# A change to a kernel

A Trainium2 kernel in raw Bass for eight cores. Each change is traced through the code before it is run; then its result is given, and at the end why.

## The inputs

From the reference program:

~~~python
D_MODEL = 1024
BATCH = 8
SEQ = 2048
DEPTH = 1
DEC_BATCH = 16
DEC_SEQ = 16
PAST_LEN = 4096
CHUNK = 64
WINDOW = 128
WIN_CHUNKS = WINDOW // CHUNK
N_HEADS = 16
N_KV_HEADS = 4
HEAD_DIM = 64
GROUP_REP = N_HEADS // N_KV_HEADS
ATTN_WIDTH = N_HEADS * HEAD_DIM
KV_WIDTH = N_KV_HEADS * HEAD_DIM
POOL_WINDOWS = (2, 4, 8, 16)
N_POOL_GROUPS = len(POOL_WINDOWS)
POOL_WIDTH = D_MODEL
POOL_GROUP = POOL_WIDTH // N_POOL_GROUPS
POOL_HIST = max(POOL_WINDOWS) - 1
N_BUCKETS = 32
MAX_DISTANCE = 128
EPS = 1e-6
NEG_INF = -1e30
SPLIT_SIZES = (ATTN_WIDTH, KV_WIDTH, KV_WIDTH, ATTN_WIDTH, POOL_WIDTH, POOL_WIDTH, D_MODEL, D_MODEL)
IN_WIDTH = sum(SPLIT_SIZES)
def setup_inputs(seed: int = 0) -> dict:
    key = jax.random.key(seed)
    ks = jax.random.split(key, 16)
    def nrm(k, shape, scale):
        return jax.random.normal(k, shape, jnp.float32) * scale
    return {
        "x_prompt": nrm(ks[0], (BATCH, SEQ, D_MODEL), 1.0),
        "x_sample": nrm(ks[1], (DEC_BATCH, DEC_SEQ, D_MODEL), 1.0),
        "state_attn_k": nrm(ks[2], (DEPTH, DEC_BATCH, WINDOW, N_KV_HEADS, HEAD_DIM), 1.0),
        "state_attn_v": nrm(ks[3], (DEPTH, DEC_BATCH, WINDOW, N_KV_HEADS, HEAD_DIM), 1.0),
        "state_pool": nrm(ks[4], (DEPTH, DEC_BATCH, POOL_HIST, POOL_WIDTH), 1.0),
        "norm_gain": 1.0 + nrm(ks[5], (DEPTH, D_MODEL), 0.1),
        "w_in": nrm(ks[6], (DEPTH, D_MODEL, IN_WIDTH), D_MODEL ** -0.5),
        "q_norm_gain": 1.0 + nrm(ks[7], (DEPTH, HEAD_DIM), 0.1),
        "k_norm_gain": 1.0 + nrm(ks[8], (DEPTH, HEAD_DIM), 0.1),
        "attn_sinks": nrm(ks[9], (DEPTH, N_HEADS), 1.0),
        "rel_bias": nrm(ks[10], (N_BUCKETS, N_HEADS), 0.5),
        "pool_w": nrm(ks[11], (DEPTH, N_POOL_GROUPS, POOL_GROUP, POOL_GROUP), POOL_GROUP ** -0.5),
        "pool_scale": 1.0 + nrm(ks[12], (DEPTH, POOL_WIDTH), 0.1),
        "w_attn_br": nrm(ks[13], (DEPTH, ATTN_WIDTH, D_MODEL), ATTN_WIDTH ** -0.5),
        "w_pool_br": nrm(ks[14], (DEPTH, POOL_WIDTH, D_MODEL), POOL_WIDTH ** -0.5),
        "w_out": nrm(ks[15], (DEPTH, D_MODEL, D_MODEL), D_MODEL ** -0.5),
    }
~~~

## The kernel

This version passes the check below. Parts that the changes do not touch are left out, as marked.

~~~python
from contextlib import ExitStack
import math
import numpy as np
import concourse.bass as bass
import concourse.mybir as mybir
from concourse.bass_utils import run_bass_kernel_spmd
F32 = mybir.dt.float32
BF16 = mybir.dt.bfloat16
ALU = mybir.AluOpType
AF = mybir.ActivationFunctionType
NCORES = 8
SEQ = 2048
D = 1024
NT = SEQ // 128
NTOK = SEQ + 32
NCH = 5
# ... lines 17 to 31 stand in the diff
    return slice(t * 128, min((t + 1) * 128, NTOK))
class Banks:
    def __init__(self):
        self.n = [0] * 8
        self.i = 0
    def rot(self, lo, n):
        self.i += 1
        return self.use(lo + self.i % n)
    def use(self, b):
        self.n[b] += 1
        return (b, self.n[b])
def plan():
    bk = Banks()
    out = []
# ... lines 46 to 94 stand in the diff
        for c in range(NCH):
            gate("pg", i, c)
    def pool_parts(lo, n):
        its = [(lo + k, GORDER[(lo + k) // NCH], (lo + k) % NCH) for k in range(n)]
# ... lines 99 to 116 left out
        return kind in ("pu", "pool")
# ... lines 118 to 120 left out
    for kind, a in pool_parts(0, NG_GATES * NCH):
# ... lines 122 to 161 left out
    first = list(pool_parts(NG_GATES * NCH, (4 - NG_GATES) * NCH))
# ... lines 163 to 206 left out
    for c in range(EARLY, NCH):
        final(c)
    return out
def build_program():
    nc = bass.Bass("TRN2", target_bir_lowering=False, dynamic_dma_scratch_size=2048)
    def din(name, shape):
# ... lines 213 to 231 stand in the diff
    svn = dout("svn", [2, 16, 256])
    sko = dout("sko", [2, 112, 256])
    svo = dout("svo", [2, 112, 256])
    po = dout("po", [128, 8, 3, 15])
    scr = nc.dram_tensor("scr", [16, 128 * 384], F32, kind="Internal").ap()
    steps = plan()
    with ExitStack() as es:
        def sb(name, shape, dt):
            return es.enter_context(nc.sbuf_tensor(name, shape, dt))
        def sem(name):
            return es.enter_context(nc.semaphore(name))
        hT = sb("hT", [128, 8, NTOK], BF16)
        qm = sb("qm", [128, 8, NTOK], BF16)
        ga = sb("ga", [128, 8, NTOK], BF16)
# ... lines 246 to 261 stand in the diff
        arena = sb("arena", [128, AT + PL], F32)
        off = [0]
        def carve(n_f32):
# ... lines 265 to 267 left out
        kT = carve(2080).bitcast(BF16).rearrange("p (b n) -> p b n", b=2)
# ... lines 269 to 277 left out
        U = carve(2784).rearrange("p (i j c) -> p i j c", i=3, j=2)
# ... lines 279 to 284 left out
        xr1 = [arena[:, AT + 4992:AT + 4992 + CH], pwf[:, 0:CH], pwf[:, CH:2 * CH], xrx[:, 0, :], xrx[:, 1, :]]
        xr = arena[:, 0:6 * 4 * CH].rearrange("p (i j c) -> p i j c", i=6, j=4)
        mo = 6 * 4 * CH
# ... lines 288 to 315 stand in the diff
        y1_sent = [sem("y1_sent%d" % i) for i in range(5)]
        pw_in = sem("pw_in")
# ... lines 318 to 332 stand in the diff
        vo_done = sem("vo_done")
        kv_sent = sem("kv_sent")
        s_sent = sem("s_sent")
# ... lines 336 to 357 left out
        at = {}
        for kind, a, banks, blocks in steps:
            at[(kind,) + a] = banks
        def full(key, i=-1):
            b, u = at[key][i]
            return filled[b], u
        def gone(key, i=-1):
            b, u = at[key][i]
            return emptied[b], u
        order, final_step = [], {}
        for si, (kind, a, banks, blocks) in enumerate(steps):
            for blk in blocks:
                if blk not in final_step:
                    order.append(blk)
                final_step[blk] = si
        number = {blk: i for i, blk in enumerate(order)}
# ... lines 374 to 380 stand in the diff
        last_pool = [("pool",) + a for kind, a, banks, blocks in steps if kind == "pool"][-1]
        sums_at, n_sums = {}, 0
        for kind, a, banks, blocks in steps:
            if kind == "pre":
# ... lines 385 to 387 left out
        for kind, a, banks, blocks in steps:
# ... lines 389 to 393 left out
        def item_shape(t, sq):
            return (t * 128, 128) if t < NT else (SEQ + 16 * sq, 16)
        def key_tile(t, sq, kb, kt, hf):
            h = slice(hf * 64, (hf + 1) * 64)
            g = slice((2 * kb + hf) * 64, (2 * kb + hf + 1) * 64)
            if t < NT:
                s = t - 1 + kt
                return kT[h, kb, s * 128:(s + 1) * 128], vv[:, s, g], 128
# ... lines 402 to 430 stand in the diff
                    e.dma_start(out=hist, in_=hist_in).then_inc(hist_sem, 16)
                    e.wait_ge(s_sent, 16)
                    for i, (c0, hh) in enumerate(((255, 0), (255, 1), (127, 0), (127, 1))):
# ... lines 434 to 438 left out
                    e.wait_ge(kf_done, 2)
                    e.dma_start(out=kn, in_=kf).then_inc(kv_sent, 16)
                    e.wait_ge(vo_done, 3)
                    e.dma_start(out=pv, in_=vo[:, 0, :]).then_inc(kv_sent, 16)
                    for bq in range(2):
                        e.dma_start(out=svn[bq], in_=vo[0:16, 1 + bq, :]).then_inc(kv_sent, 16)
                elif kind == "early":
# ... lines 446 to 448 left out
                    e.wait_ge(*full(last_pool))
# ... lines 450 to 460 left out
                elif kind == "fin":
                    c, jb = a
                    i = 2 * c + jb // 4
                    dst = yT[i, :, (jb % 4) * CH:(jb % 4 + 1) * CH]
                    e.wait_ge(*gone(("fin", c, jb)))
                    if c < EARLY:
                        n = early_fins.index(a)
                        e.dma_start(out=dst, in_=xr1[n % 5]).then_inc(y1_sent[n % 5], 16)
# ... lines 469 to 471 left out
                    else:
                        e.dma_start(out=dst, in_=xr[:, i - 4, jb % 4, :]).then_inc(y_sent, 16)
# ... lines 474 to 478 left out
            e.wait_ge(o_state, 16 * 4)
        @block.gpsimd
        def _(e):
# ... lines 482 to 495 stand in the diff
            e.dma_start(out=kTst, in_=skT).then_inc(st_in, 16)
            e.dma_start(out=vst, in_=sv.rearrange("s t c -> t s c")).then_inc(st_in, 16)
            ns = 0
            n_m = 0
            for si, (kind, a, banks, blocks) in enumerate(steps):
                for i in loads_at.get(si, ()):
# ... lines 502 to 508 stand in the diff
                    Ui, A, B = U[:, it % 3, :, :], A_, B_
                    if it == 0:
                        e.wait_ge(inv_in, 16)
                        e.wait_ge(hist_sem, 16)
                    e.wait_ge(*gone(("pu", it, g, 0, c)))
                    e.wait_ge(*gone(("pu", it, g, 1, c)))
                    if c == NCH - 1:
                        e.tensor_copy(out=Ui[:, :, 400:464].rearrange("p j (s x) -> p j s x", s=2)[:, :, :, 0:16], in_=hist[:, b0:b0 + 2, :, :]).then_inc(tail_in, 1)
                        e.wait_ge(tail_in, it // NCH + 1)
# ... lines 518 to 527 left out
                    if w >= 4:
                        e.tensor_tensor(out=B[:, :, 4:L], in0=A[:, :, 4:L], in1=A[:, :, 2:L - 2], op=ALU.add).then_inc(sums, 1)
# ... lines 530 to 534 left out
                    if w >= 16:
                        e.wait_ge(sums, ns)
                        e.tensor_tensor(out=B[:, :, 16:L], in0=A[:, :, 16:L], in1=A[:, :, 8:L - 8], op=ALU.add).then_inc(sums, 1)
                        ns += 1
                    if c == 0:
                        F = A if g in (0, 2) else B
                        e.wait_ge(sums, ns)
                        e.tensor_tensor(out=F[:, :, 16:32], in0=F[:, :, 16:32], in1=invc[:, b0:b0 + 2, :], op=ALU.mult).then_inc(sums, 1)
                        ns += 1
                elif kind == "br1" and a[2] == 1:
                    jb, c, _ = a
                    e.wait_ge(*gone(("br1",) + a))
                    e.tensor_tensor(out=mT[:, jb, cols(c)], in0=tt[:, n_m % 2, 0, :], in1=tt[:, n_m % 2, 1, :], op=ALU.add).then_inc(mTd, 1)
                    n_m += 1
                elif kind == "br":
                    jb, c = a
                    e.wait_ge(*gone(("br", jb, c)))
                    e.tensor_tensor(out=mT[:, jb, cols(c)], in0=tt[:, n_m % 2, 0, :], in1=tt[:, n_m % 2, 1, :], op=ALU.add).then_inc(mTd, 1)
                    n_m += 1
# ... lines 554 to 575 stand in the diff
                    e.activation(out=S_sb, in_=pb[b][0:16, 0:384], func=AF.Copy).then_inc(emptied[b], 1)
                    e.wait_ge(par_in, 16)
                    e.activation(out=esink[:, 0, :], in_=sink_t, func=AF.Exp).then_inc(esink_done, 1)
                elif kind == "qa":
                    b, u = banks[0]
# ... lines 581 to 603 stand in the diff
                        e.wait_ge(parts, 7)
                    dst = (ga if typ == "ag" else gp)[:, i, cols(c)]
                    e.activation(out=dst, in_=pb[b][:, 0:CH], func=AF.Silu).then_inc(emptied[b], 1)
                elif kind == "bias":
                    for i, (ab, hh) in enumerate(((0, 0), (0, 1), (1, 0), (1, 1))):
                        e.wait_ge(toe, 16 * 4)
                        e.activation(out=E[:, ab, hh * 8:(hh + 1) * 8, :].rearrange("p h q -> p (h q)"), in_=est[:, i, :], func=AF.Exp).then_inc(e_exp, 1)
                elif kind == "sc":
                    t, sq, kb, kt = a
# ... lines 613 to 620 left out
                    e.activation(out=praw[0:nk, n % 2, :, 0:4 * nq], in_=pb01[0:nk, :, 0:4 * nq], func=AF.Exp, scale=0.125).then_inc(sc_gone, 1)
                elif kind == "norm":
                    t, sq, kb = a
# ... lines 624 to 655 left out
                elif kind == "gm1":
                    jb, c, w = a
                    b, u = banks[0]
                    if jb == 0 and c == 0 and w == 0:
# ... lines 660 to 662 left out
                        e.wait_ge(*full(last_pool))
                    if jb:
                        e.wait_ge(th_done, jb)
                    e.wait_ge(filled[b], u)
                    e.activation(out=z1[:, 2 * c + w, :], in_=pb[b][:, 0:CH], func=AF.Exp, scale=-1.0).then_inc(emptied[b], 1)
                elif kind == "gm":
# ... lines 669 to 671 left out
                    for w in range(2):
                        b, u = banks[w]
                        e.wait_ge(filled[b], u)
                        if n_m >= 2:
                            e.wait_ge(*gone(("br",) + merges[2 * 8 + n_m - 2], w))
                        e.activation(out=th[:, n_m % 2, w, :], in_=pb[b][:, 0:CH], func=AF.Tanh, scale=0.5).then_inc(emptied[b], 1)
                    n_m += 1
        @block.vector
# ... lines 680 to 701 stand in the diff
                    b, u = banks[0]
                    e.wait_ge(filled[b], u)
                    if t >= NT - 1:
                        e.tensor_copy(out=vo[0:n, n_vo, :], in_=pb[b][0:n, 0:256]).then_inc(vo_done, 1)
# ... lines 706 to 722 stand in the diff
                    e.tensor_copy(out=eparts[:, 0, :], in_=esink[:, 0, :]).then_inc(parts, 1)
                    e.wait_ge(parts, 1)
                    e.tensor_tensor(out=esink[:, 1, :], in0=esink[:, 0, :], in1=eparts[:, 0, :], op=ALU.subtract).then_inc(parts, 1)
                    e.wait_ge(parts, 2)
                    e.tensor_copy(out=eparts[:, 1, :], in_=esink[:, 1, :]).then_inc(parts, 1)
                    e.wait_ge(parts, 3)
                    e.tensor_tensor(out=esink[:, 2, :], in0=esink[:, 1, :], in1=eparts[:, 1, :], op=ALU.subtract).then_inc(parts, 1)
                    e.wait_ge(parts, 4)
                    e.tensor_scalar_mul(out=esink[:, 3, :], in0=eparts[:, 0, :], scalar1=emask[:, 0:1]).then_inc(parts, 1)
                    e.wait_ge(parts, 5)
                    e.scalar_tensor_tensor(out=esink[:, 4, :], in0=eparts[:, 1, :], scalar=emask[:, 1:2], in1=esink[:, 3, :], op0=ALU.mult, op1=ALU.add).then_inc(parts, 1)
                    e.wait_ge(parts, 6)
                    e.scalar_tensor_tensor(out=esr[:, :, :, :].rearrange("p b f r -> p (b f r)"), in0=esink[:, 2, :], scalar=emask[:, 2:3], in1=esink[:, 4, :], op0=ALU.mult, op1=ALU.add).then_inc(parts, 1)
# ... lines 736 to 740 left out
                elif kind == "sc":
                    t, sq, kb, kt = a
# ... lines 743 to 751 left out
                elif kind == "norm":
                    t, sq, kb = a
# ... lines 754 to 776 left out
                elif kind == "mix":
                    it, g, c = a
                    w = 2 << g
                    F = A_ if g in (0, 2) else B_
# ... lines 781 to 785 left out
                    ins = e.scalar_tensor_tensor(out=mixed[:, it % 2, :, 0:n], in0=F[:, :, 16:16 + n], scalar=1.0 / w, in1=U[:, it % 3, :, 16:16 + n], op0=ALU.mult, op1=ALU.subtract)
                    if c == NCH - 1:
                        for j in range(2):
                            ins = e.scalar_tensor_tensor(out=mixed[:, it % 2, j, 384:416].rearrange("p (s x) -> p s x", s=2),
# ... lines 790 to 792 left out
                elif kind == "pool":
                    it, g, c = a
                    for ob in range(2):
                        b, u = banks[ob]
                        blk = 2 * g + ob
# ... lines 798 to 809 left out
                elif kind == "br":
                    jb, c = a
                    for w in range(2):
# ... lines 813 to 817 left out
                        e.scalar_tensor_tensor(out=tt[:, n_m % 2, w, :], in0=th[:, n_m % 2, w, :], scalar=1.0, in1=pb[b][:, 0:CH], op0=ALU.add, op1=ALU.mult).then_inc(emptied[b], 1)
                    n_m += 1
                elif kind == "fin":
                    c, jb = a
                    b, u = banks[0]
                    e.wait_ge(filled[b], u)
# ... lines 824 to 831 left out
                    e.scalar_tensor_tensor(out=xs_, in0=pb[b][:, 0:CH], scalar=1.0 if c < EARLY else 0.5, in1=xs_, op0=ALU.mult, op1=ALU.add).then_inc(emptied[b], 1)
        @block.tensor
        def _(e):
            ready = set()
            def weights(blocks):
                for blk in blocks:
# ... lines 838 to 899 stand in the diff
                        wv = ring[:, number[("v", kc // 4, 0)] % RING, (kc % 4) * 256:(kc % 4 + 1) * 256]
                        ins = e.matmul(pb[b][0:n, 0:256], lhsT=hT[:, kc, t0:t0 + n], rhs=wv, start=(kc == 0), stop=(kc == 7))
                    ins.then_inc(filled[b], 1)
# ... lines 903 to 908 stand in the diff
                    q0, nq = item_shape(t, sq)
                    if t == 0 and kb == 0:
                        e.wait_ge(*gone(("qa",) + units[-1]))
                        e.wait_ge(*gone(("v", NT, 1)))
                    if t == NT:
                        e.wait_ge(st_in, 32)
                    n = n_score[a]
                    if n == 1:
                        for b, u in banks:
                            e.wait_ge(emptied[b], u)
                    else:
                        e.wait_ge(sc_gone, n - 1)
                    for hf in range(2):
                        kk, v_, nk = key_tile(t, sq, kb, kt, hf)
                        ins = e.matmul(pb[hf][0:nk, 0:4 * nq].rearrange("p (r q) -> p r q", r=4), lhsT=kk,
                                       rhs=qm[hf * 64:(hf + 1) * 64, kb * 4:(kb + 1) * 4, q0:q0 + nq], start=True, stop=True)
                    ins.then_inc(sc_full, 1)
                elif kind == "pv":
                    t, sq, kb = a
                    q0, nq = item_shape(t, sq)
                    W = 4 * nq
# ... lines 930 to 940 left out
                    for kt in kts:
                        n = n_score[a + (kt,)]
                        e.wait_ge(pt_full, n)
                        first, last = kt == kts[0], kt == kts[-1]
                        nk = key_tile(t, sq, kb, kt, 0)[2]
                        for hf in range(2):
                            kk, v_, nk = key_tile(t, sq, kb, kt, hf)
                            ins = e.matmul(pb[bo][hf * 64:(hf + 1) * 64, 0:W], lhsT=v_, rhs=pt[0:nk, n % 4, hf, 0:W], start=first, stop=last)
                        if last:
                            ins.then_inc(filled[bo], 1)
                        for hf in range(2):
                            ins = e.matmul(pb[bd][hf * 64:(hf + 1) * 64, 0:W], lhsT=ones_bf[0:nk, :], rhs=pt[0:nk, n % 4, hf, 0:W], start=False, stop=last)
# ... lines 953 to 958 left out
                elif kind == "pool":
# ... lines 960 to 964 left out
                    for ob in range(2):
# ... lines 966 to 968 left out
                        for kc in range(2):
                            ins = e.matmul(pb[b][:, 0:CH], lhsT=wb[:, g % 2, kc, ob * 128:(ob + 1) * 128], rhs=mixed[:, it % 2, kc, :], start=(kc == 0), stop=(kc == 1))
# ... lines 971 to 1026 left out
    for i, (typ, j) in enumerate(STORED):
        nat = np.arange(128) + 128 * j
        if typ in start:
# ... lines 1030 to 1045 left out
def kernel(x_prompt, x_sample, state_attn_k, state_attn_v, state_pool, norm_gain, w_in,
           q_norm_gain, k_norm_gain, attn_sinks, rel_bias, pool_w, pool_scale,
           w_attn_br, w_pool_br, w_out):
    f = lambda a: np.ascontiguousarray(np.asarray(a, dtype=np.float32))
    if "nc" not in _CACHE:
# ... lines 1051 to 1060 stand in the diff
        inv[:, blk, :] = w * (np.float32(1.0) / np.minimum(w, np.arange(16) + 1).astype(np.float32))
    par = np.zeros((128, 37), np.float32)
    par[:, 0] = np.tile(f(q_norm_gain)[0], 2)
# ... lines 1064 to 1072 stand in the diff
    x_prompt = f(x_prompt)
    x_sample = f(x_sample)
    sk_ = f(state_attn_k)[0].reshape(16, 128, 256)
    sv_ = f(state_attn_v)[0].reshape(16, 128, 256)
    spl_ = f(state_pool)[0]
    in_maps = []
# ... lines 1079 to 1085 stand in the diff
        m["skr"] = np.ascontiguousarray(sk2[:, 16:])
        m["sv"] = np.ascontiguousarray(sv_[2 * c:2 * c + 2])
        h = np.zeros((128, 8, 2, 16), np.float32)
        h[:, :, :, 1:] = spl_[2 * c:2 * c + 2].reshape(2, 15, 8, 128).transpose(3, 2, 0, 1)
# ... lines 1090 to 1096 left out
    ks = [r[c]["kn"].transpose(2, 1, 0).reshape(160, 4, 64) for c in range(NCORES)]
# ... lines 1098 to 1106 left out
~~~

## The check

Each version is built for the chip and then run in the instruction-level simulator with its race detector on. The run must end, and the outputs must be finite and agree with the reference within bounds. A version can fail by a data race, a semaphore race, a deadlock, NaN or inf, wrong values, a read of memory that it has not written, or a refusal by the build. The simulator fills memory that was never written with NaN and refuses most reads of bytes that still belong to an earlier tile. The race detector takes semaphore waits and drains, with what follows from them, as order. Queue order serves between TensorE's matmuls and transposes, except in the row-tile case below; on another engine it does not order a compute instruction's write after an earlier compute instruction's read, whatever the distance. It also counts as data races, when nothing orders them, two engines on one PSUM bank and 32-partition quadrant, reads included; two matmuls from different row tiles of one tiling mode into one bank and quadrant; and two Pool instructions in which different Q7 cores both read or both write the same 16 partitions, the cores being counted from each operand's start partition. A wait on an engine's compute instruction covers its earlier compute instructions. Most reads of SBUF or PSUM bytes last written under another tensor's name are refused, padding included.

## Change 1, to the kernel above

~~~diff
--- before.py
+++ after.py
@@ -17,15 +17,19 @@
 CH = NTOK // NCH
 EPS = 1e-6
 RING = 8
-XS = 8
 GORDER = (3, 2, 1, 0)
 NG_GATES = 3
 EARLY = 2
 EARLY_TILES = (EARLY * CH + 127) // 128
-NEW_TILES = [[t for t in range(NT + 1) if (c * CH + 127) // 128 <= t < (c * CH + CH + 127) // 128] for c in range(NCH)]
+TILES = [[t for t in range(NT + 1) if c * CH < min(t * 128 + 128, NTOK) <= c * CH + CH] for c in range(NCH)]
 STORED = [(typ, i) for typ, n in (("k", 2), ("v", 2), ("q", 8), ("ag", 8), ("pu", 8), ("pg", 8), ("ma", 8), ("mp", 8),
                                   ("wa", 8), ("wp", 8), ("wo", 8), ("pw", 2)) for i in range(n)]
 NBLK = len(STORED)
+SQUARES = ((1, 0, 0, 0), (1, 1, 0, 1), (2, 0, 1, 0), (2, 1, 1, 1), (3, 0, 1, 5), (3, 1, 2, 0), (4, 0, 2, 4), (4, 1, 2, 5))
+MEANS = ((0, 4), (1, 3), (2, 2), (3, 1))
+NORMS = {(0, 4): range(0, 3), (0, 5): range(3, 8), (1, 4): range(0, 4), (1, 5): range(4, 8),
+         (2, 3): range(0, 3), (2, 4): range(3, 6), (2, 5): range(6, 8),
+         (3, 2): range(0, 2), (3, 3): range(2, 4), (3, 4): range(4, 6), (3, 5): range(6, 8)}
 def cols(c):
     return slice(c * CH, (c + 1) * CH)
 def tile_cols(t):
@@ -46,49 +50,44 @@
     def step(kind, *a, banks=(), blocks=()):
         out.append((kind, a, list(banks), list(blocks)))
     waiting = []
-    nt = [0]
     def unit(typ, i, c):
         step("qa", typ, i, c, banks=[bk.rot(0, 5)], blocks=[(typ, i, 0)])
-        flush()
         waiting.append((typ, i, c))
-    def flush():
-        while waiting:
-            step("qb", *waiting.pop(), banks=[bk.use(5)])
-    def turn():
-        nt[0] += 1
-        return bk.use(6 + nt[0] % 2)
-    def xb(t):
-        step("xb", t, banks=[turn()])
+        if len(waiting) == 3:
+            step("qb", waiting.pop(0), waiting.pop(0))
     def values(t):
         for sq in range(1 if t < NT else 2):
-            step("v", t, sq, banks=[turn()], blocks=[("v", 0, 0), ("v", 1, 0)])
-    step("gain", banks=[bk.use(0), bk.use(1)])
-    step("xa", 0)
-    for t in NEW_TILES[0]:
-        if t < 3:
-            step("xa", t + 1)
-        xb(t)
-        if t < 3:
-            values(t)
+            step("v", t, sq, banks=[bk.use(7)], blocks=[("v", 0, 0), ("v", 1, 0)])
+    def mean(c):
+        step("ms", c, banks=[bk.use(7)])
+    def norms(c, ks):
+        for k in ks:
+            step("ht", c, k)
+    for p in range(4):
+        step("sq", 0, p)
+    mean(0)
+    norms(0, range(8))
     for c in range(NCH):
-        nxt = NEW_TILES[c + 1] if c + 1 < NCH else []
-        old = NEW_TILES[c][3:] if c == 0 else NEW_TILES[c]
         for n, (typ, i) in enumerate([("k", 0), ("k", 1), ("q", 0), ("q", 1), ("q", 2), ("q", 3)]):
             unit(typ, i, c)
-            for t in nxt[n:n + 1]:
-                step("xa", t)
-            for t in old[n:n + 1]:
+            for cs, p, cw, nw in SQUARES:
+                if (cw, nw) == (c, n):
+                    step("sq", cs, p)
+                    if p == 1:
+                        step("tree", cs)
+            if (c, n) in MEANS:
+                mean(c + 1)
+            for t in TILES[c][n - 2 + (c == 0) * -1 + (c == 4):][:1] if n - 2 - (c == 0) + (c == 4) >= 0 else []:
                 values(t)
-            if n >= 2:
-                for t in nxt[n - 2:n - 1]:
-                    xb(t)
-        if c == 0:
-            step("setup", banks=[bk.use(5)])
+            if (c, n) in NORMS:
+                norms(c + 1, NORMS[c, n])
+        if c == 1:
+            step("setup", banks=[bk.use(7)])
     step("toeplitz")
     for i in range(4, 8):
         for c in range(NCH):
             unit("q", i, c)
-    flush()
+    step("qb", waiting.pop(0), waiting.pop(0))
     def gate(typ, i, c):
         step("gate", typ, i, c, banks=[bk.rot(0, 8)], blocks=[(typ, i, 0)])
     for i in range(8):
@@ -213,19 +212,17 @@
         return nc.dram_tensor(name, shape, F32, kind="ExternalInput").ap()
     def dout(name, shape):
         return nc.dram_tensor(name, shape, F32, kind="ExternalOutput").ap()
-    x = din("x", [NTOK, D])
     xT = din("xT", [10, 128, 4 * CH])
     wts = din("wts", [NBLK, 128, 1024])
     skT = din("skT", [128, 2, 2, 128])
     skr = din("skr", [2, 112, 256])
     sv = din("sv", [2, 128, 256])
     hist_in = din("hist_in", [128, 8, 2, 16])
-    ng = din("ng", [1, D])
     par = din("par", [128, 37])
     cINV = din("cINV", [128, 128])
     rb = din("rb", [32, 16])
     cG = din("cG", [32, 384])
-    cM = din("cM", [128, 256])
+    cM = din("cM", [128, 128])
     yT = dout("yT", [10, 128, 4 * CH])
     kn = dout("kn", [128, 2, 160])
     pv = dout("pv", [128, 256])
@@ -246,16 +243,14 @@
         gp = sb("gp", [128, 8, NTOK], BF16)
         ring = sb("ring", [128, RING, 1024], BF16)
         pw_sb = sb("pw_sb", [128, 2, 1024], BF16)
-        cm = sb("cm", [128, 256], BF16)
+        bd_bf = sb("bd_bf", [128, 128], BF16)
         ones_bf = sb("ones_bf", [128, 64], BF16)
         pars = sb("pars", [128, 37], F32)
         invc = sb("invc", [128, 8, 16], F32)
         esr = sb("esr", [128, 2, 2, 4], BF16)
         xrx = sb("xrx", [128, 2, CH], F32)
-        st = sb("st", [128, NT + 1, 4], F32)
         pout = sb("pout", [128, 8, 3, 15], F32)
-        ident, bd_bf = cm[:, 0:128], cm[:, 128:256]
-        qgcol, kgcol, psc8, sink_t, emask = pars[:, 0:1], pars[:, 1:2], pars[:, 10:18], pars[:, 18:34], pars[:, 34:37]
+        qgcol, kgcol, gain8, psc8, sink_t, emask = pars[:, 0:1], pars[:, 1:2], pars[:, 2:10], pars[:, 10:18], pars[:, 18:34], pars[:, 34:37]
         mT = qm
         AT = 2080 + 2304 + 2048 + 256 + 256 + 256 + 2048 + 1024 + 1024
         PL = 832 + 3 * 928 + 2 * 928
@@ -288,28 +283,28 @@
         th = arena[:, mo:mo + 2 * CH].bitcast(BF16).rearrange("p (i w c) -> p i w c", i=2, w=2)
         gpf = gp[:, :, :].rearrange("p b n -> p (b n)").bitcast(F32)
         gaf = ga[:, :, :].rearrange("p b n -> p (b n)").bitcast(F32)
-        xbuf = gpf[:, 0:XS * 1024].rearrange("p (i c) -> p i c", i=XS)
-        hp = gaf[:, 0:2048].bitcast(BF16).rearrange("p (i c) -> p i c", i=4)
-        junk = gaf[:, 2048:2560].bitcast(BF16)
-        gain_bc = gaf[:, 2560:3584]
-        sqr = gaf[:, 3584:4416].bitcast(BF16).rearrange("p (i c) -> p i c", i=4)
-        rst = gaf[:, 4416:4416 + 4 * CH].rearrange("p (i c) -> p i c", i=4)
-        kf = gaf[:, 6080:6400].rearrange("p (b c) -> p b c", b=2)
-        vo = gaf[:, 6400:7168].rearrange("p (i c) -> p i c", i=3)
-        S_sb = gaf[0:16, 7168:7552]
-        G_sb = gaf[0:32, 7552:7936]
-        tb = gaf[0:32, 7936:7952]
-        ones_f = gaf[0:1, 7952:8080]
-        esink = gaf[:, 8080:8160].rearrange("p (i c) -> p i c", i=5)
-        eparts = gaf[:, 8160:8176].bitcast(BF16).rearrange("p (i c) -> p i c", i=2)
-        g_row = qm[0:1, 0, :].bitcast(F32)[:, 0:1024]
+        xbuf = gpf[:, 0:16 * CH].rearrange("p (i k c) -> p i k c", i=2, k=8)
+        rst = gpf[:, 16 * CH:20 * CH].rearrange("p (i w c) -> p i w c", i=2, w=2)
+        sqf = gaf[:, 0:3328].rearrange("p (k c) -> p k c", k=8)
+        sqr = gaf[:, 3328:4160].bitcast(BF16).rearrange("p (i c) -> p i c", i=4)
+        rsx = gaf[:, 4160:4992].rearrange("p (i c) -> p i c", i=2)
+        kf = gaf[:, 4992:5312].rearrange("p (b c) -> p b c", b=2)
+        vo = gaf[:, 5312:6080].rearrange("p (i c) -> p i c", i=3)
+        S_sb = gaf[0:16, 6080:6464]
+        G_sb = gaf[0:32, 6464:6848]
+        tb = gaf[0:32, 6848:6864]
+        ones_f = gaf[:, 6864:6992]
+        esink = gaf[:, 6992:7072].rearrange("p (i c) -> p i c", i=5)
+        eparts = gaf[:, 7072:7088].bitcast(BF16).rearrange("p (i c) -> p i c", i=2)
         psum = es.enter_context(nc.psum_tensor("psum", [128, 8 * 512], F32))
         pb = [psum[:, i * 512:(i + 1) * 512] for i in range(8)]
         pb01 = psum[:, 0:1024].rearrange("p (f c) -> p f c", f=2)
+        pb56 = psum[:, 5 * 512:7 * 512].rearrange("p (f c) -> p f c", f=2)
         filled = [sem("filled%d" % i) for i in range(8)]
         emptied = [sem("emptied%d" % i) for i in range(8)]
         w_in = [sem("w_in%d" % i) for i in range(RING)]
-        x_in = [sem("x_in%d" % i) for i in range(XS)]
+        x0_in = [sem("x0_in%d" % i) for i in range(4)]
+        x_in = [sem("x_in%d" % i) for i in range(4)]
         xr_in = [sem("xr_in%d" % i) for i in range(6)]
         y_sent = sem("y_sent")
         xr1_in = [sem("xr1_in%d" % i) for i in range(5)]
@@ -318,15 +313,17 @@
         add1 = sem("add1")
         tail_in = sem("tail_in")
         par_in = sem("par_in")
-        gain_in = sem("gain_in")
         rb_in = sem("rb_in")
         inv_in = sem("inv_in")
         cm_in = sem("cm_in")
         ones_done = sem("ones_done")
-        gain_done = sem("gain_done")
         esink_done = sem("esink_done")
-        stat = sem("stat")
-        hp_done = sem("hp_done")
+        xsq_done = sem("xsq_done")
+        tree = sem("tree")
+        rx_done = sem("rx_done")
+        h_done = sem("h_done")
+        mean_full = sem("mean_full")
+        mean_gone = sem("mean_gone")
         sq_done = sem("sq_done")
         rs_done = sem("rs_done")
         kf_done = sem("kf_done")
@@ -374,7 +371,7 @@
         loads_at = {}
         for i in range(RING, len(order)):
             loads_at.setdefault(final_step[order[i - RING]] + 1, []).append(i)
-        units = [a for kind, a, banks, blocks in steps if kind == "qb"]
+        units = [u for kind, a, banks, blocks in steps if kind == "qb" for u in a]
         items = [a for kind, a, banks, blocks in steps if kind == "pv"]
         merges = [a[0:2] for kind, a, banks, blocks in steps if kind == "br" or (kind == "br1" and a[2] == 1)]
         early_fins = [a for kind, a, banks, blocks in steps if kind == "fin" and a[0] < EARLY]
@@ -402,29 +399,27 @@
             if kt == 0:
                 return kTst[h, sq, kb, :], vst[:, sq, g], 128
             return kT[h, kb, SEQ + 16 * sq:SEQ + 16 * sq + 16], vv[0:16, NT + sq, g], 16
-        NX = NT + 1
-        def x_load(e, t):
-            n = 128 if t < NT else 32
-            e.dma_start(out=xbuf[0:n, t % XS, :], in_=x[t * 128:t * 128 + n, :]).then_inc(x_in[t % XS], 16)
+        def x_load(e, c):
+            for p in range(2):
+                e.dma_start(out=xbuf[:, c % 2, 4 * p:4 * p + 4, :].rearrange("p k c -> p (k c)"), in_=xT[2 * c + p]).then_inc(x_in[2 * (c % 2) + p], 16)
         def residual(e, n):
             c, jb = early_fins[n]
             e.dma_start(out=xr1[n % 5], in_=xT[2 * c + jb // 4, :, (jb % 4) * CH:(jb % 4 + 1) * CH]).then_inc(xr1_in[n % 5], 16)
         @block.sync
         def _(e):
-            for t in range(4):
-                x_load(e, t)
+            for p in range(4):
+                e.dma_start(out=xbuf[:, 0, 2 * p:2 * p + 2, :].rearrange("p k c -> p (k c)"), in_=xT[p // 2, :, (p % 2) * 2 * CH:(p % 2 + 1) * 2 * CH]).then_inc(x0_in[p], 16)
             e.dma_start(out=pars[:, :], in_=par).then_inc(par_in, 16)
-            for t in range(4, XS):
-                x_load(e, t)
+            x_load(e, 1)
             e.dma_start(out=tb, in_=rb).then_inc(rb_in, 16)
             e.dma_start(out=G_sb, in_=cG).then_inc(rb_in, 16)
             e.dma_start(out=invc[:, :, :], in_=cINV.rearrange("p (a b) -> p a b", a=8)).then_inc(inv_in, 16)
             for kind, a, banks, blocks in steps:
-                if kind == "xa":
-                    t, = a
-                    if t + XS < NX:
-                        e.wait_ge(hp_done, t + 1)
-                        x_load(e, t + XS)
+                if kind == "ht":
+                    c, k = a
+                    if k == 7 and c + 2 < NCH:
+                        e.wait_ge(h_done, 8 * (c + 1))
+                        x_load(e, c + 2)
                 elif kind == "toeplitz":
                     e.wait_ge(*gone(("setup",)))
                     e.dma_start(out=scr.rearrange("h (r i) -> h r i", i=384), in_=S_sb.unsqueeze(1).to_broadcast([16, 128, 384])).then_inc(s_sent, 16)
@@ -482,14 +477,13 @@
             def load(i):
                 typ, j, _ = order[i]
                 e.dma_start(out=ring[:, i % RING, :], in_=wts[STORED.index((typ, j))]).then_inc(w_in[i % RING], 16)
-            e.dma_start(out=cm[:, :], in_=cM).then_inc(cm_in, 16)
-            e.memset(ones_f, 1.0).then_inc(ones_done, 1)
+            e.dma_start(out=bd_bf[:, :], in_=cM).then_inc(cm_in, 16)
+            e.memset(ones_f, 1.0 / D).then_inc(ones_done, 1)
             e.memset(ones_bf[:, :], 1.0).then_inc(ones_done, 1)
             e.memset(U[:, 0, :, 0:16], 0.0).then_inc(halo, 1)
-            for i in range(4):
-                load(i)
-            e.wait_ge(x_in[3], 16)
-            for i in range(4, RING):
+            load(0)
+            e.wait_ge(x0_in[2], 16)
+            for i in range(1, RING):
                 load(i)
             for j in range(2):
                 e.dma_start(out=pw_sb[:, j, :], in_=wts[STORED.index(("pw", j))]).then_inc(pw_in, 16)
@@ -502,7 +496,18 @@
                     prev = steps[final_step[order[i - RING]]]
                     e.wait_ge(*full((prev[0],) + prev[1]))
                     load(i)
-                if kind == "pre":
+                if kind == "tree":
+                    c, = a
+                    n = 4 * (c - 1)
+                    e.wait_ge(xsq_done, 4 + 2 * (c - 1) + 1)
+                    e.tensor_tensor(out=sqf[:, 0:2, :], in0=sqf[:, 0:2, :], in1=sqf[:, 2:4, :], op=ALU.add).then_inc(tree, 1)
+                    e.wait_ge(xsq_done, 4 + 2 * (c - 1) + 2)
+                    e.tensor_tensor(out=sqf[:, 4:6, :], in0=sqf[:, 4:6, :], in1=sqf[:, 6:8, :], op=ALU.add).then_inc(tree, 1)
+                    e.wait_ge(tree, n + 2)
+                    e.tensor_tensor(out=sqf[:, 0:2, :], in0=sqf[:, 0:2, :], in1=sqf[:, 4:6, :], op=ALU.add).then_inc(tree, 1)
+                    e.wait_ge(tree, n + 3)
+                    e.tensor_tensor(out=sqf[:, 0, :], in0=sqf[:, 0, :], in1=sqf[:, 1, :], op=ALU.add).then_inc(tree, 1)
+                elif kind == "pre":
                     it, g, c = a
                     w, b0 = 2 << g, 2 * g
                     L = 432 if c < NCH - 1 else 464
@@ -554,22 +559,26 @@
         @block.scalar
         def _(e):
             n_q = n_n = n_m = 0
-            e.dma_start(out=g_row, in_=ng).then_inc(gain_in, 16)
             for kind, a, banks, blocks in steps:
-                if kind == "gain":
-                    for i in range(2):
-                        b, u = banks[i]
-                        e.wait_ge(filled[b], u)
-                        e.activation(out=gain_bc[:, i * 512:(i + 1) * 512], in_=pb[b][:, :], func=AF.Copy).then_inc(emptied[b], 1)
-                elif kind == "xa":
-                    t, = a
-                    n = 128 if t < NT else 32
-                    e.wait_ge(x_in[t % XS], 16 * (t // XS + 1))
-                    e.activation(out=junk[0:n, :], in_=xbuf[0:n, t % XS, :], func=AF.Square, scale=1.0 / 32.0, accum_out=st[0:n, t, 0:1]).then_inc(stat, 1)
-                    e.wait_ge(stat, 3 * t + 1)
-                    e.activation(out=st[0:n, t, 1:2], in_=st[0:n, t, 0:1], func=AF.Ln, bias=EPS).then_inc(stat, 1)
-                    e.wait_ge(stat, 3 * t + 2)
-                    e.activation(out=st[0:n, t, 2:3], in_=st[0:n, t, 1:2], func=AF.Exp, scale=-0.5).then_inc(stat, 1)
+                if kind == "sq":
+                    c, p = a
+                    if c == 0:
+                        ks = slice(2 * p, 2 * p + 2)
+                        e.wait_ge(x0_in[p], 16)
+                    else:
+                        ks = slice(4 * p, 4 * p + 4)
+                        e.wait_ge(*full(("ms", c - 1)))
+                        e.wait_ge(x_in[2 * (c % 2) + p], 16 * ((c + 1) // 2))
+                    e.activation(out=sqf[:, ks, :], in_=xbuf[:, c % 2, ks, :], func=AF.Square).then_inc(xsq_done, 1)
+                elif kind == "ms":
+                    c, = a
+                    b, u = banks[0]
+                    e.wait_ge(filled[b], u)
+                    if c >= 2:
+                        e.wait_ge(h_done, 8 * (c - 1))
+                    e.activation(out=rsx[:, c % 2, :], in_=pb[b][:, 0:CH], func=AF.Ln, bias=EPS).then_inc(emptied[b], 1)
+                    e.wait_ge(emptied[b], u)
+                    e.activation(out=rsx[:, c % 2, :], in_=rsx[:, c % 2, :], func=AF.Exp, scale=-0.5).then_inc(rx_done, 1)
                 elif kind == "setup":
                     b, u = banks[0]
                     e.wait_ge(filled[b], u)
@@ -581,23 +590,23 @@
                     n_q += 1
                     e.wait_ge(filled[b], u)
                     if n_q > 4:
-                        e.wait_ge(*full(("qb",) + units[n_q - 5]))
+                        e.wait_ge(mean_full, (n_q - 5) // 2 + 1)
                     e.activation(out=sqr[:, n_q % 4, :], in_=pb[b][:, 0:CH], func=AF.Square).then_inc(sq_done, 1)
                 elif kind == "qb":
-                    b, u = banks[0]
-                    i = units.index(a) + 1
-                    e.wait_ge(filled[b], u)
-                    if i > 4:
-                        e.wait_ge(*gone(("qa",) + units[i - 5]))
-                    e.activation(out=rst[:, i % 4, :], in_=pb[b][:, 0:CH], func=AF.Ln, bias=EPS).then_inc(emptied[b], 1)
-                    e.wait_ge(emptied[b], u)
-                    e.activation(out=rst[:, i % 4, :], in_=rst[:, i % 4, :], func=AF.Exp, scale=-0.5).then_inc(rs_done, 1)
+                    n = units.index(a[0]) // 2 + 1
+                    e.wait_ge(mean_full, n)
+                    if n > 2:
+                        e.wait_ge(*gone(("qa",) + units[2 * n - 6]))
+                        e.wait_ge(*gone(("qa",) + units[2 * n - 5]))
+                    e.activation(out=rst[:, n % 2, :, :], in_=pb56[:, :, 0:CH], func=AF.Ln, bias=EPS).then_inc(mean_gone, 1)
+                    e.wait_ge(mean_gone, n)
+                    e.activation(out=rst[:, n % 2, :, :], in_=rst[:, n % 2, :, :], func=AF.Exp, scale=-0.5).then_inc(rs_done, 1)
                 elif kind == "gate":
                     typ, i, c = a
                     b, u = banks[0]
                     e.wait_ge(filled[b], u)
                     if i == 0 and c == 0:
-                        e.wait_ge(hp_done, NX)
+                        e.wait_ge(h_done, 8 * NCH)
                         e.wait_ge(*gone(("qa",) + units[-1]))
                         e.wait_ge(kv_sent, 16 * 4)
                         e.wait_ge(s_sent, 16)
@@ -680,22 +689,12 @@
         def _(e):
             n_n = n_m = n_vo = 0
             for kind, a, banks, blocks in steps:
-                if kind == "xa":
-                    t, = a
-                    n = 128 if t < NT else 32
-                    e.wait_ge(stat, 3 * (t + 1))
-                    if t == 0:
-                        for i in range(2):
-                            e.wait_ge(*gone(("gain",), i))
-                    if t >= 4:
-                        e.wait_ge(*full(("xb", t - 4)))
-                    e.scalar_tensor_tensor(out=hp[0:n, t % 4, :], in0=xbuf[0:n, t % XS, :], scalar=st[0:n, t, 2:3], in1=gain_bc[0:n, :], op0=ALU.mult, op1=ALU.mult).then_inc(hp_done, 1)
-                elif kind == "xb":
-                    t, = a
-                    n = 128 if t < NT else 32
-                    b, u = banks[0]
-                    e.wait_ge(filled[b], u)
-                    e.tensor_copy(out=hT[:, :, tile_cols(t)], in_=pb[b][:, :].bitcast(BF16).rearrange("p (k c) -> p k c", k=8)[:, :, 0:n]).then_inc(emptied[b], 1)
+                if kind == "ht":
+                    c, k = a
+                    if c == 0 and k == 0:
+                        e.wait_ge(par_in, 16)
+                    e.wait_ge(rx_done, c + 1)
+                    e.scalar_tensor_tensor(out=hT[:, k, cols(c)], in0=xbuf[:, c % 2, k, :], scalar=gain8[:, k:k + 1], in1=rsx[:, c % 2, :], op0=ALU.mult, op1=ALU.mult).then_inc(h_done, 1)
                 elif kind == "v":
                     t, sq = a
                     n = 128 if t < NT else 16
@@ -706,17 +705,15 @@
                         n_vo += 1
                     e.tensor_copy(out=vv[0:n, t + sq, :], in_=pb[b][0:n, 0:256]).then_inc(emptied[b], 1)
                 elif kind == "qb":
-                    typ, i, c = a
-                    b, u = at[("qa",) + a][0]
-                    n = units.index(a) + 1
+                    n = units.index(a[0]) // 2 + 1
                     e.wait_ge(rs_done, n)
-                    if n == 1:
-                        e.wait_ge(par_in, 16)
-                    gcol = kgcol if typ == "k" else qgcol
-                    if typ == "k" and c == NCH - 1:
-                        e.scalar_tensor_tensor(out=kf[:, i, :], in0=pb[b][:, 256:CH], scalar=gcol, in1=rst[:, n % 4, 256:CH], op0=ALU.mult, op1=ALU.mult).then_inc(kf_done, 1)
-                    dst = kT[:, i, cols(c)] if typ == "k" else qm[:, i, cols(c)]
-                    e.scalar_tensor_tensor(out=dst, in0=pb[b][:, 0:CH], scalar=gcol, in1=rst[:, n % 4, :], op0=ALU.mult, op1=ALU.mult).then_inc(emptied[b], 1)
+                    for w, (typ, i, c) in enumerate(a):
+                        b, u = at["qa", typ, i, c][0]
+                        gcol = kgcol if typ == "k" else qgcol
+                        if typ == "k" and c == NCH - 1:
+                            e.scalar_tensor_tensor(out=kf[:, i, :], in0=pb[b][:, 256:CH], scalar=gcol, in1=rst[:, n % 2, w, 256:CH], op0=ALU.mult, op1=ALU.mult).then_inc(kf_done, 1)
+                        dst = kT[:, i, cols(c)] if typ == "k" else qm[:, i, cols(c)]
+                        e.scalar_tensor_tensor(out=dst, in0=pb[b][:, 0:CH], scalar=gcol, in1=rst[:, n % 2, w, :], op0=ALU.mult, op1=ALU.mult).then_inc(emptied[b], 1)
                 elif kind == "setup":
                     e.wait_ge(par_in, 16)
                     e.wait_ge(esink_done, 1)
@@ -838,62 +835,57 @@
                     if blk not in ready:
                         ready.add(blk)
                         e.wait_ge(w_in[number[blk] % RING], 16 * (number[blk] // RING + 1))
-            def project(bank, blk, src, c):
+            def project(bank, blk, src, c, first=False):
                 wb = ring_block(blk)
                 b, u = bank
                 if u > 1:
                     e.wait_ge(emptied[b], u - 1)
                 for kc in range(8):
+                    if first:
+                        e.wait_ge(h_done, 8 * c + kc + 1)
                     ins = e.matmul(pb[b][:, 0:CH], lhsT=wb[:, kc, :], rhs=src[:, kc, cols(c)], start=(kc == 0), stop=(kc == 7))
                 ins.then_inc(filled[b], 1)
-            n_q = 0
             for kind, a, banks, blocks in steps:
-                if kind == "gain":
-                    e.wait_ge(ones_done, 2)
-                    e.wait_ge(gain_in, 16)
-                    for i in range(2):
-                        b, u = banks[i]
-                        e.matmul(pb[b][:, :], lhsT=ones_f, rhs=g_row[:, i * 512:(i + 1) * 512], start=True, stop=True).then_inc(filled[b], 1)
+                if kind == "ms":
+                    c, = a
+                    b, u = banks[0]
+                    if u > 1:
+                        e.wait_ge(emptied[b], u - 1)
+                    if c == 0:
+                        e.wait_ge(ones_done, 2)
+                        for k in range(8):
+                            e.wait_ge(xsq_done, k // 2 + 1)
+                            ins = e.matmul(pb[b][:, 0:CH], lhsT=ones_f, rhs=sqf[:, k, :], start=(k == 0), stop=(k == 7))
+                    else:
+                        e.wait_ge(tree, 4 * c)
+                        ins = e.matmul(pb[b][:, 0:CH], lhsT=ones_f, rhs=sqf[:, 0, :], start=True, stop=True)
+                    ins.then_inc(filled[b], 1)
                 elif kind == "setup":
                     b, u = banks[0]
                     e.wait_ge(rb_in, 32)
                     if u > 1:
                         e.wait_ge(emptied[b], u - 1)
                     e.matmul(pb[b][0:16, 0:384], lhsT=tb, rhs=G_sb, start=True, stop=True).then_inc(filled[b], 1)
-                elif kind == "xb":
-                    t, = a
-                    n = 128 if t < NT else 32
-                    b, u = banks[0]
-                    if t == 0:
-                        e.wait_ge(cm_in, 16)
-                    e.wait_ge(hp_done, t + 1)
-                    if u > 1:
-                        e.wait_ge(emptied[b], u - 1)
-                    for kc in range(8):
-                        ins = e.transpose(out=pb[b][:, :].bitcast(BF16)[:, kc * 128:kc * 128 + n], in_=hp[0:n, t % 4, kc * 128:(kc + 1) * 128], identity=ident[0:n, 0:n])
-                    ins.then_inc(filled[b], 1)
                 elif kind == "qa":
                     typ, i, c = a
                     weights(blocks)
-                    if typ == "k" and i == 0:
-                        for t in NEW_TILES[c][-2:]:
-                            e.wait_ge(*gone(("xb", t)))
-                    project(banks[0], blocks[0], hT, c)
+                    project(banks[0], blocks[0], hT, c, typ == "k" and i == 0)
                 elif kind == "qb":
-                    b, u = banks[0]
-                    n_q += 1
-                    e.wait_ge(sq_done, n_q)
-                    if u > 1:
-                        e.wait_ge(emptied[b], u - 1)
-                    e.matmul(pb[b][:, 0:CH], lhsT=bd_bf, rhs=sqr[:, n_q % 4, :], start=True, stop=True).then_inc(filled[b], 1)
+                    n = units.index(a[0]) // 2 + 1
+                    if n == 1:
+                        e.wait_ge(cm_in, 16)
+                    else:
+                        e.wait_ge(mean_gone, n - 1)
+                    e.wait_ge(sq_done, 2 * n)
+                    for w in range(2):
+                        ins = e.matmul(pb[5 + w][:, 0:CH], lhsT=bd_bf[:, :], rhs=sqr[:, (2 * n - 1 + w) % 4, :], start=True, stop=True)
+                    ins.then_inc(mean_full, 1)
                 elif kind == "v":
                     t, sq = a
                     n = 128 if t < NT else 16
                     t0 = t * 128 + 16 * sq
                     b, u = banks[0]
                     weights(blocks)
-                    if t < 3:
-                        e.wait_ge(*gone(("xb", t)))
                     if u > 1:
                         e.wait_ge(emptied[b], u - 1)
                     for kc in range(8):
@@ -903,6 +895,8 @@
                 elif kind == "gate":
                     typ, i, c = a
                     weights(blocks)
+                    if typ == "pg" and i == 0 and c == 0:
+                        e.wait_ge(mean_gone, len(units) // 2)
                     project(banks[0], blocks[0], hT, c)
                 elif kind == "sc":
                     t, sq, kb, kt = a
@@ -1051,10 +1045,9 @@
         _CACHE["nc"] = build_program()
         _CACHE["G"] = _bucket_onehot()
     nc = _CACHE["nc"]
-    cm = np.zeros((128, 256), np.float32)
-    cm[:, 0:128] = np.eye(128)
-    cm[0:64, 128:192] = 1.0 / 64.0
-    cm[64:128, 192:256] = 1.0 / 64.0
+    cm = np.zeros((128, 128), np.float32)
+    cm[0:64, 0:64] = 1.0 / 64.0
+    cm[64:128, 64:128] = 1.0 / 64.0
     inv = np.zeros((128, 8, 16), np.float32)
     for blk in range(8):
         w = 2 << (blk // 2)
@@ -1064,9 +1057,10 @@
     par[:, 1] = np.tile(f(k_norm_gain)[0], 2)
     par[:, 18:34] = f(attn_sinks)[0]
     par[0:3, 34:37] = np.eye(3)
+    par[:, 2:10] = f(norm_gain)[0].reshape(8, 128).T
     par[:, 10:18] = f(pool_scale)[0].reshape(8, 128).T
     common = {
-        "ng": f(norm_gain), "par": par, "rb": f(rel_bias),
+        "par": par, "rb": f(rel_bias),
         "wts": _lay_weights(f(w_in)[0], f(w_attn_br)[0], f(w_pool_br)[0], f(w_out)[0], f(pool_w)[0]),
         "cG": _CACHE["G"], "cM": cm, "cINV": inv.reshape(128, 128),
     }
@@ -1079,7 +1073,6 @@
     for c in range(NCORES):
         m = dict(common)
         xc = np.concatenate([x_prompt[c], x_sample[2 * c:2 * c + 2].reshape(32, D)], 0)
-        m["x"] = xc
         m["xT"] = np.ascontiguousarray(xc.reshape(NCH, CH, 2, 4, 128).transpose(0, 2, 4, 3, 1).reshape(10, 128, 4 * CH))
         sk2 = sk_[2 * c:2 * c + 2]
         m["skT"] = np.ascontiguousarray(sk2.reshape(2, 128, 2, 128).transpose(3, 0, 2, 1))
~~~

### Trace

1. Hunks in order.
 - Constants: `XS` and `NEW_TILES` go; `TILES`, `SQUARES`, `MEANS` and `NORMS` arrive.
 - `plan()`: `xa`/`xb`/`gain` become `sq`/`tree`/`ms`/`ht`. `qb` now covers two units and declares no banks (5 and 6 implicit). `v`, `ms` and `setup` use bank 7.
 - Inputs: `x` and `ng` go, and `cM` is 128 wide.
 - SBUF: `cm` becomes `bd_bf`, `st` goes, `gain8` is added, and the views over `gpf` and `gaf` are re-laid.
 - Semaphores: `x0_in`, four `x_in`, `xsq_done`, `tree`, `rx_done`, `h_done`, `mean_full`, `mean_gone`.
 - sync: loads by chunk. Pool: the `tree` sums. scalar: `sq`, `ms`, paired `qb`. vector: `ht`, paired `qb`. tensor: `ms`, paired `qb`, h waits.
 - Host: `cm`, `par[:, 2:10]`.

2. Sizes. NTOK=2080 and CH=416. `gpf` and `gaf` hold 8*2080/2=8320 floats each. `xbuf` takes 16*416=6656 and `rst` 6656 to 8320, exactly full. In `gaf`: sqf 0-3328 (8*416), sqr to 4160 (832 floats = 4*416 bf16), rsx to 4992, kf to 5312, vo to 6080, S_sb to 6464, G_sb to 6848, tb to 6864, ones_f to 6992, esink to 7072 and eparts to 7088. No overlap.

3. Does TILES cover every value tile once? Tile ends are 128(t+1), with t=16 ending at 2080. c0: ends in (0,416], t=0,1,2. c1: to 832, t=3,4,5 (ends 512,640,768). c2: to 1248, t=6,7,8 (1152). c3: to 1664, t=9..12 (1664). c4: t=13..16. The index is `n - 2 - (c == 0) + (c == 4)`. For c0, n=3,4,5 gives 0,1,2. For c1 and c2, n=2..5 gives 0..3, enough for three. For c3 it gives 0..3, all four. For c4, n=1..5 gives 0..4, all four. Precedence in the first slice is `n-2+((c==0)*-1)+(c==4)`, the same number. All 17 tiles are covered.

4. NORMS and MEANS. Mean 1 comes at (0,4), then norms c=1 0-2 at (0,4) and 3-7 at (0,5). Mean 2 is at (1,3), norms at (1,4) and (1,5). Mean 3 at (2,2), norms at (2,3..5). Mean 4 at (3,1), norms at (3,2..5). Each chunk gets eight.

5. SQUARES: (1,0) at (0,0), (1,1) at (0,1), tree 1. Chunk 2: (1,0) and (1,1). Chunk 3: (1,5) and (2,0). Chunk 4: (2,4) and (2,5). Each tree precedes its mean, and each `sq` c follows mean c-1: sq 2 at (1,0) follows mean 1 at (0,4); sq 3 at (1,5) follows mean 2 at (1,3); sq 4 at (2,4) follows mean 3 at (2,2).

6. Pairing of `qb`. Units: 6 per chunk times 5 = 30, plus 20, = 50. At three waiting, two pop, so `qb` follows units 3, 5, 7, ... 49, leaving units 48+1... After unit 3 one remains; each two more units reach three again. After unit 49 one remains, unit 50 makes two, and the last step pops both. 25 pairs. The list comes out in unit order, as `units` expects: `units[2n-2], units[2n-1]` form pair n.

7. Banks of qa: `bk.rot(0,5)` gives 1,2,3,4,0. Unit m reuses the bank of m-5 and waits `emptied` at u-1, met by the vector's `qb` of the pair holding unit m-5. Unit 6 needs unit 1, pair 1, planned after unit 3. Unit 7 needs unit 2. Unit 8 needs unit 3, pair 2, planned after unit 5. No cycle. Only the vector increments `emptied[0..4]` here, once per unit; the scalar `Square` increments `sq_done`. ACT's read precedes DVE's on the bank, since DVE waits `rs_done`, which follows `mean_full`, which follows `sq_done`. The kf read also precedes, on the same engine.

8. sqr slots. On scalar, unit n_q writes slot n_q%4. For n_q=5 it waits `mean_full >= (0)//2+1 = 1`: pair 1 read slots 1 and 2, and unit 5 writes slot 1. For n_q=6 it waits 1 (slot 2). For n_q=7, 2: pair 2 used slots 3 and 0. The matmul reads `(2n-1+w)%4`: 1,2 then 3,0. Pair 1 is planned after unit 3 on scalar, before unit 5. It holds. Last: unit 50 waits 46//2... (45)//2+1=23, and units 45, 46 are pair 23. Correct.

9. rst and banks 5, 6. Pair n writes rst n%2. For n=3 it waits `gone` of units[0] and units[1], pair 1. Tensor pair n waits `mean_gone >= n-1`. But `mean_gone` counts only the Ln; the scalar wait on `mean_gone` n orders the Exp after the Ln. Exp increments `rs_done` to n. Is the semaphore exact? Ln n can only follow `mean_full` n, itself after `mean_gone` n-1. Both matmuls are on TensorE, and `ins` is the second, which covers the first. Ln reads `pb56[:, :, 0:CH]`, two banks in one ACT instruction; the PSUM page limits one bank to a matmul output, and the existing `sc` Exp reads `pb01` similarly. Operands are [128,2,416] on both sides.

10. Bank 5 and 6 counters. `use(5)` and `use(6)` are no longer called before the gates. Gates rotate `rot(0,8)` with u starting at 1 for banks 5 and 6, so `project` does not wait there. The diff adds `if typ == "pg" and i == 0 and c == 0: e.wait_ge(mean_gone, len(units)//2)` = 25. Is "pg" 0 0 the first gate? After the last `qb`, the plan defines `gate`, then `for i in range(8):` whose printed body continues into `for c in range(NCH): gate("pg", i, c)`. The hidden part is only hunk context, which shows `for i in range(8):` followed directly by line 94-95's `for c in range(NCH):`. So pg 0 0 is first. Bank-7 users (v, ms, setup) carry counts, so a gate in bank 7 waits on `emptied[7]`.

11. Bank 7: every user increments `filled[7]` and `emptied[7]` once. `v` on vector: for t>=15 the vo copy increments `vo_done`, then the vv copy `emptied`. `ms` on scalar: the Ln increments `emptied[b]`. `setup`: Copy. Different engines increment, but each u needs `emptied >= u-1` before the fill, so the order is strict. The scalar self wait `emptied[b] >= u` after its Ln is met only by that Ln: no other user can raise to u. Could it be raised further? Waiting for >= is unaffected.
 Order of engines: mean(1) sits at (0,4) after values(0) at (0,3); within one n the mean precedes values. Tensor, scalar and vector all walk one plan, so each wait refers to earlier steps.

12. First chunk. Sync loads four quarter pieces `xT[p//2, :, (p%2)*2*CH:...]` into `xbuf[:,0,2p:2p+2]`: row xT[2c+p] holds blocks 4p..4p+3, per the host transpose (10,128,4*CH). p=0,1 give blocks 0-3. Right. A 3-D slice `[:,0,2p:2p+2,:]` merges k and c contiguously. `sq` 0 p waits `x0_in[p]`, writes sqf, increments `xsq_done` to p+1. Tensor waits k//2+1: 1,1,2,2,... Right.
 ones_f holds 1/1024 in fp32, [128,128], so the product broadcasts the mean of squares on all partitions. `lhsT` and `rhs` are both F32. Ln with EPS, then Exp at -0.5, gives rsqrt. A float `bias=EPS` appeared in the removed code and still appears in `qb`.

13. `ones_f` writer: Pool memset; `ones_done` 2 includes it. `e.wait_ge(ones_done, 2)` on tensor at c 0 covers later means.

14. Chunk c>=1 loads: `x_load(1)` at once into slot 1 with x_in[2], x_in[3]; c=2 into slot 0 with x_in[0], x_in[1]; c=3 in 2,3; c=4 in 0,1. The scalar waits `x_in[2*(c%2)+p] >= 16*((c+1)//2)`: c=1:16, c=2: (3//2)=1, 16; c=3: 32; c=4: (5//2)=2, 32. Right. Reuse: after ht(c,7), sync waits `h_done >= 8*(c+1)`, then loads c+2 into slot c%2. Readers of the slot are ACT's Square and DVE's ht; ht follows rx_done, which follows the mean, which follows xsq. So all reads are covered. Sync's `for kind` only blocks on earlier steps.

15. sqf reuse. sq c=1 p=0 writes sqf[0:4] after `full(("ms",0))`, so matmuls have finished reading. sq c>=2 waits full of ms c-1, which read only sqf[0]; but that follows `tree` 4(c-1), covering all Pool reads of sqf. Does `tree` wait cover earlier Pool instructions? Each increments it. Transitively: scalar → filled[7] → TensorE waited `tree >= 4c`. Holds.
 Tree: first op waits `xsq_done >= 4+2(c-1)+1`: c=1 gives 5, after sq(1,0) = 5. Adds 0:2 and 2:4. Second waits 6: 4:6 += 6:8. Third waits tree n+2, fourth n+3. All start on partition 0, so Q7 cores touch the same partitions in order; the first two ops, with no wait between, touch disjoint bytes, core k on the same partitions in each. Between the fourth op and the next chunk's first, the ms wait intervenes.

16. rsx: ms c writes c%2; c>=2 waits `h_done >= 8*(c-1)`, so ht of chunk c-2 is done: 8(c-1) = chunks 0..c-2. Right. ht waits `rx_done >= c+1`. The Ln then in-place Exp are ordered by the `emptied` wait.

17. hT consumers. `project(first)` for k 0 waits `h_done >= 8c+kc+1` per kc; later units and v tiles in the chunk follow on TensorE. v tile t needs columns up to min(128(t+1),2080) <= 416(c+1), and starts possibly in chunk c-1. All present, and v for c comes after k0. `h_done` is in order: ht (c,k) increments singly on DVE in order c, k, and a wait covers earlier ones. h_done of chunk c+1 precedes k0 of c+1 in plan.

18. Deadlock check: ht(c+1) on DVE waits rx_done from scalar, whose ms waits filled[7] from tensor, whose ms waits `tree` from Pool, which waits scalar sq. On Pool, steps also include ring loads: `e.wait_ge(*full(prev...))` waits for `prev`, the final step of a block. `final_step` indexes the step listing the block; `loads_at` uses final_step+1, at that step's processing. With `full((prev[0],)+prev[1])`, `at[key][-1]` must have banks: `qa`, `v`, `gate` do. Loads at index s wait only steps before s. Tensor's qa may wait for a load that Pool reaches after a `tree`, whose inputs are earlier scalar steps. All backward in plan.
 Ring: order k0, k1, q0..q3 with (v,0),(v,1): first 8 blocks: k0,k1,q0,q1, then v at n=3 c=0: after unit q1, v0,v1, then q2,q3. That is 8 blocks, RING 8, all live over five chunks. v's final step is values(16). Load q4 needs k0's slot after the (4,0) step. Fine. `number` for v in `ring[..., number[("v", kc//4, 0)]]` stands.
 Initial loads: load(0), then wait x0_in[2], others. No dependence on compute.

19. Setup at c==1: bank 7, S_sb written by scalar after filled; tensor waits rb_in 32. S_sb and G_sb are in gaf, and gate writes into ga wait at i 0 c 0. Gate's region reuse: first gate is pg, whose dst is `gp` = xbuf and rst. ACT waits `h_done 40` (all ht reads), `gone(("qa",)+units[-1])` (rst's last reader), kv_sent, s_sent. Later "ag" writes over sqf, esink: the visible `e.wait_ge(parts, 7)` is in that branch. sqr's last matmul read precedes mean_full 25. sqf's last Pool and TensorE reads precede h_done 40. kf and vo: kv_sent 64. tb and G_sb: read by setup, before s_sent. rsx read by ht. The arena view `U` and others are not touched by these.

20. PV in bank users: `sc` starts using banks 0,1; the counted `emptied` there comes from plan banks. Waits `gone(("qa",)+units[-1])` and `gone(("v", NT, 1))` remain. `gone` for `qa` uses `at[("qa",)...]`, step kind qa with a=(typ,i,c): matches. Duplicate keys: `("ms",c)`, `("sq",...)` unique. `early` steps and the hidden `full` calls may name removed kinds, but the left-out lines are unchanged code; lines such as `e.wait_ge(*gone(...))` there cannot be read.

21. par: `gain8 = pars[:, 2:10]`, written by host `par[:, 2:10]` as reshape(8,128).T, so block k on column k: matches feature k*128+p. `par[:, 0]`, 1 untouched. DVE waits par_in at c 0 k 0; the qb on DVE, which lost its par_in wait, comes later on DVE. `cm_in`: tensor waits at n==1, before bd_bf's first read. The cast DMA F32→BF16 is on gpsimd, which the Trainium skill requires for a cast. `S_sb` uses partitions 0-15; fine.

22. Operand legality. ht: in0 xbuf SBUF, scalar [P,1] fp32, in1 rsx SBUF, output bf16, all at partition 0. Pool tensor_tensor in SBUF. The qb DVE op reads one PSUM input and one SBUF rst. DVE's PSUM bank against TensorE: banks are held until emptied. The k fp32 tail `rst[:, n%2, w, 256:CH]` is 160 wide, kf 160.
 `kf_done` counts 2: units (k,0,4) and (k,1,4). rst zone reuse is protected by gone on the main op, issued after the kf op on DVE, so a wait covers both.

23. SBUF total falls: cm 512 B→256 B, st gone. `rst` in gpf versus xbuf: disjoint.
 WAR: pg writes over `rst` wait on the last unit's `emptied`; units[-1] is in pair 25, whose second op follows the first; pair 24's also. Good.

24. Weighing. The removed waits (`hp_done`, `stat`, `gain_done`, `xb` gones) have matching replacements, and no printed use of the old names remains. The riskiest new access is the sharing of banks 5 and 6 with the gates, whose counters start afresh; `e.wait_ge(mean_gone, len(units) // 2)` closes it. Next is the sqf overwrite, closed by `e.wait_ge(*full(("ms", c - 1)))`. The residual risk lies in left-out lines. The forecast is a pass.

Verdict before the run: it passes the check (chance of passing: 83 in 100).

### Result

The version passed the check.

## Why change 1 passed

A near version failed with a semaphore race:

~~~text
SemaphoreRace: Activation (I-749) waits for semaphore $128 x_in0 >= 16, which can be met by SP (I-51) (incremented it to 16) and also by SP (I-57) (incremented it to 32): on hardware the wait may pass after either.
~~~

From that version to this one:

~~~diff
--- before.py
+++ after.py
@@ -305,5 +305,5 @@
         w_in = [sem("w_in%d" % i) for i in range(RING)]
         x0_in = [sem("x0_in%d" % i) for i in range(4)]
-        x_in = [sem("x_in%d" % i) for i in range(2)]
+        x_in = [sem("x_in%d" % i) for i in range(4)]
         xr_in = [sem("xr_in%d" % i) for i in range(6)]
         y_sent = sem("y_sent")
@@ -402,5 +402,5 @@
         def x_load(e, c):
             for p in range(2):
-                e.dma_start(out=xbuf[:, c % 2, 4 * p:4 * p + 4, :].rearrange("p k c -> p (k c)"), in_=xT[2 * c + p]).then_inc(x_in[p], 16)
+                e.dma_start(out=xbuf[:, c % 2, 4 * p:4 * p + 4, :].rearrange("p k c -> p (k c)"), in_=xT[2 * c + p]).then_inc(x_in[2 * (c % 2) + p], 16)
         def residual(e, n):
             c, jb = early_fins[n]
@@ -569,5 +569,5 @@
                         ks = slice(4 * p, 4 * p + 4)
                         e.wait_ge(*full(("ms", c - 1)))
-                        e.wait_ge(x_in[p], 16 * c)
+                        e.wait_ge(x_in[2 * (c % 2) + p], 16 * ((c + 1) // 2))
                     e.activation(out=sqf[:, ks, :], in_=xbuf[:, c % 2, ks, :], func=AF.Square).then_inc(xsq_done, 1)
                 elif kind == "ms":
~~~

The easiest place to break was the completion count of the `xbuf` loads. Sync issues `x_load(e, 1)` at the start and load 2 once `h_done` reaches 8, which depends on chunk 0 alone. Nothing orders load 2 after load 1's completion or after the scalar's wait for chunk 1.

In the near version both incremented `x_in[p]`, so `x_in0 >= 16` could be met by either. The message names I-51 and I-57; the counts 16 and 32 on `x_in0` make them loads 1 and 2 for p=0, and in that version only the wait before the first Square of chunk 1 asks `x_in0` for 16, so I-749 is that one.

Here `x_in[2 * (c % 2) + p]` gives load 1 indices 2 and 3, load 2 indices 0 and 1. Sharing returns only at loads 3 and 4. Load 3 waits for `h_done` 16, which follows `rx_done` 2, mean 1, the tree and both Squares of chunk 1, hence their waits; load 4 likewise follows chunk 2's through `h_done` 24. The wait `16 * ((c + 1) // 2)` gives 16, 16, 32, 32, matching the counts per slot.

The message gives the checker's rule: one wait must not be meetable by one increment and also by another that is unordered with it. The Trainium skill's DMA page states the same danger for two DMAs in flight on one semaphore and asks for one per in-flight slot. A chip run of either version is not run.

The trace in hindsight. The forecast was right. Step 14 decided it: it recounts the loads onto `x_in[2]`, `x_in[3]`, `x_in[0]`, `x_in[1]`, finds the waits 16, 16, 32, 32, and ties slot reuse to `h_done` through ht, mean and Square. It asked this for the buffer bytes only; it never asked whether a later load could meet an earlier wait, though its chain answers that too. Step 24 then ranked other accesses as riskiest. Step 15 is false where it says that no wait stands between the first two tree sums: the second waits on `xsq_done`, though not on the first sum, and the step's conclusion holds. Step 24 lists `gain_done` among the removed waits, but the diff removes only its declaration. Step 20 left open the left-out lines that might name removed kinds; the clean run settles that doubt.

To carry over. When loads into alternating buffer slots are prefetched, check for each wait on their semaphore that every later load counting on it is ordered after that wait, or after the completion of the loads which the wait counts. A semaphore per in-flight slot, as the Trainium skill's DMA page asks, gives that here.
